# A change to a kernel

A Trainium2 kernel in raw Bass. Each change is traced through the code before it is run; then its result is given, and at the end why.

## The inputs

From the reference program:

~~~python
D_MODEL = 1024
BATCH = 1
SEQ = 256
DEPTH = 2
DEC_BATCH = 8
DEC_SEQ = 8
PAST_LEN = 1024
PAGE_SIZE = 128
H_A = 4
DK_A = 64
DV_A = 128
RET_CHUNK = 128
H_B = 4
DH_B = 64
DIL_PATTERNS = ((128, 1), (512, 4), (2048, 16))
WIN_MAX = 2048
H_C = 4
DQK_C = 32
DV_C = 64
H_X = 4
DH_X = D_MODEL // H_X
N_MEM = 256
D_FF = 2816
N_BUCKETS = 32
MAX_DISTANCE = 128
BLOCK = 128
ROPE_BASE = 10000.0
LN_EPS = 1e-5
RMS_EPS = 1e-6
NEG_INF = -1e30
DEEPNORM_ALPHA = (2 * DEPTH) ** 0.25
DEEPNORM_BETA = (8 * DEPTH) ** -0.25
IN_SPLITS = (H_A * DK_A, H_A * DK_A, H_A * DV_A, H_A * DV_A, H_B * DH_B, H_B * DH_B, H_B * DH_B, H_C * 2 * DQK_C, H_C * 2 * DQK_C, H_C * DV_C)
D_IN = sum(IN_SPLITS)
D_MIX = H_A * DV_A + H_B * DH_B + H_C * DV_C
kernel_name = "hybrid_ret_dilated_diff_step"
~~~

The reference program's inputs, by name, type and shape:

~~~text
x_prompt: float32 [1, 256, 1024]
x_sample: float32 [8, 8, 1024]
mem_prompt: float32 [1, 256, 1024]
cache_diff_k: float32 [80, 2, 128, 4, 64]
cache_diff_v: float32 [80, 2, 128, 4, 64]
cache_win_k: float32 [8, 2, 1024, 4, 64]
cache_win_v: float32 [8, 2, 1024, 4, 64]
state_ret: float32 [8, 2, 4, 64, 128]
cache_mem_k: float32 [8, 2, 256, 4, 256]
cache_mem_v: float32 [8, 2, 256, 4, 256]
page_table: int32 [8, 8]
w_in: float32 [2, 1024, 3072]
w_out: float32 [2, 1024, 1024]
diff_lambda: float32 [2, 4, 32]
diff_subln_g: float32 [2, 64]
rel_bias: float32 [32, 8]
w_xq: float32 [2, 1024, 1024]
w_xk: float32 [2, 1024, 1024]
w_xv: float32 [2, 1024, 1024]
w_xo: float32 [2, 1024, 1024]
ffn1_in: float32 [2, 1024, 5632]
ffn1_out: float32 [2, 2816, 1024]
ffn2_in: float32 [2, 1024, 5632]
ffn2_out: float32 [2, 2816, 1024]
ln_g: float32 [2, 4, 1024]
ln_b: float32 [2, 4, 1024]
~~~

## The kernel

This version passes the check below. Parts that the changes do not touch are left out, as marked.

~~~python
import math
from contextlib import ExitStack
import numpy as np
import concourse.bass as bass
from concourse import mybir
F32 = mybir.dt.float32
F32R = mybir.dt.float32r
I32 = mybir.dt.int32
ALU = mybir.AluOpType
ACT = mybir.ActivationFunctionType
AX = mybir.AxisListType
P = 128
D = 1024
KD = D // P
SEQ, DB, DT = 256, 8, 8
NS = DB * DT
T = SEQ + NS
L = 2
PAST, PAGE = 1024, 128
NPG = PAST // PAGE
F = 2816
NF = F // P
HX = 4
NH = 2 * HX
NBUCKET = 32
WK = 768
OFF = PAST + DT - 1
NU = 1288
# ... lines 29 to 32 left out
XSCALE = 256.0 ** -0.5
RING = 4
SEGMENTS = [("w16", 22), ("w11", 16), ("w16", 32), ("w16", 22), ("w11", 16)]
SLOTS = sum(n for _, n in SEGMENTS)
POS_FFN1, POS_MIX, POS_FFN2 = 0, 38, 70
FFN_SLOTS = NF + 2 * KD
# ... lines 39 to 52 stand in the diff
BATCHES = [{"diff_dec": 3, "win_dec": 2}.get(k, 1) for k, _ in ITEMS]
BEFORE = [sum(BATCHES[:i]) for i in range(NI)]
NB = sum(BATCHES)
DECODE = [k[-3:] == "dec" for k, _ in ITEMS]
PROMPTS = [DECODE[:i + 1].count(False) for i in range(NI)]
SCORES_AT = [0 if d else 3 for d in DECODE]
LAST_IN_CACHE = max(n for k, n in PLACES[0] if k == "win_dec")
def place_of(kind, n):
    return int((kind, n) in PLACES[1])
def transfers(kind, n):
    items = PLACES[place_of(kind, n)]
# ... lines 64 to 70 stand in the diff
    def __init__(self, sem, per_layer, first=0):
        self.sem, self.per_layer, self.first = sem, per_layer, first
    def upto(self, layer, n):
        return layer * self.per_layer + (self.first + n)
def view(ap, dims):
    ap = ap[:]
    return bass.AP(ap.tensor, ap.offset, [list(ap.ap[0])] + [list(d) for d in dims])
def build(nc, a, o):
    ctx = ExitStack()
    with ctx:
# ... lines 81 to 86 left out
        ring = sb("ring", [P, RING, 2048])
# ... lines 88 to 140 left out
        pt = sb("pt", [1, DB * NPG], I32)
        own_first = sb("own_first", [P, 3, 256])
        ps = ctx.enter_context(nc.psum_tensor("ps", [P, 8, 512], F32))
        def part(name, shape, at):
            return nc.alloc_sbuf_tensor_at(name, shape, F32R, offset=at)
# ... lines 146 to 164 left out
        rp = [tflat[:, at:at + 256].rearrange("p (h d) -> p h d", h=8) for at in (0, 256, 768, 1024)]
# ... lines 166 to 211 left out
        w_used = signal("w_used", SLOTS, RING)
        values_ready = [signal(f"values_ready{i}", 16 * value_transfers(*PLACES[i // 2][-1])) for i in range(4)]
        kv_ready = [signal(f"kv_ready{i}", 16 * transfers(*PLACES[i // 2][-1])) for i in range(4)]
# ... lines 215 to 227 left out
        lo_w = signal("lo_w", 2 * FFN_SLOTS)
# ... lines 229 to 258 left out
        s_psum = signal("s_psum", NI)
# ... lines 260 to 264 left out
        o_psum = signal("o_psum", NI)
# ... lines 266 to 305 left out
        def layer_of(ap, l):
            return ap[bass.ds(l, 1)].rearrange("a p c -> (a p) c")
        cflat, rflat = (t[:, :, :].rearrange("p a b -> p (a b)") for t in (cache, ring))
        def entry(kind, n, b2, at, w):
            place, base = (rflat, 4096 * (1 - b2)) if place_of(kind, n) else (cflat, 4096 * b2)
            return place[:, base + at:base + at + w]
        def token_bank(n, g):
            return 3 + (3 * n + g + 3) % 5
        TOKEN_AT = (1536, 0, 512, 1024)
# ... lines 315 to 318 left out
        def after(kind, g):
            return ITEMS.index((kind, g)) + 1
        def half_done(eng, l, q):
            if q % 2:
                eng.wait_ge(w_used.sem, w_used.upto(l, POS_MIX + q // 2 + 1))
                return
            for s, first, before in ((out_psum, H_XO, 4), (qx_psum, H_XQ, 0), (mv_psum, H_MV, 0), (mk_psum, H_MK, 0),
                                     (out_psum, H_OUT, 0), (tm_psum, H_TM, 0), (fm_psum, H_FM, 0)):
# ... lines 327 to 329 left out
        passed = {e: sem(f"passed_{e}") for e in ("sp", "pe", "dve")}
# ... lines 331 to 343 left out
        def _(sp):
# ... lines 345 to 347 left out
            for dst, name, n in ((lamv, "diff_lambda", L * 128), (subg, "diff_subln_g", L * 64)):
                sp.dma_start(view(dst, [[1, n]]), bass.AP(a[name].tensor, 0, [[0, P], [1, n]])).then_inc(small_in, 16)
# ... lines 350 to 354 left out
            sp.dma_start(hank[:, :, :], bass.AP(a["brow"].tensor, OFF - 255, [[1, P], [NU, NH], [1, 256]])).then_inc(hank_in, 16)
            for dst, h0, at, n in ((hank_d, HX, 0, 1032), (hank_w[:, 256:776], 0, 512, 520)):
                src = bass.AP(a["brow"].tensor, h0 * NU + at, [[NU, HX], [1, DT], [1, n]])
                sp.dma_start(dst, src).then_inc(hank_in, 16)
            for h in range(HX):
                src = bass.AP(a["brow"].tensor, h * NU, [[1, DT], [16, 32], [1, 8]])
                sp.dma_start(hank_w[DT * h:DT * h + DT, 0:256], src).then_inc(hank_in, 16)
# ... lines 362 to 367 left out
            sp.wait_ge(const_in, 16 * len(CONSTS + LATE))
            for l in range(L):
                def page_numbers(g):
                    return [nc.values_load_multi_w_load_instructions(
                        pt[0:1, g * (2 * NPG) + b2 * NPG:g * (2 * NPG) + b2 * NPG + NPG], [mybir.EngineType.SP],
# ... lines 373 to 383 stand in the diff
                    sp.dma_start(entry(kind, g, b2, n * part, n), src)\
                        .then_inc(ready[2 * place_of(kind, g) + b2].sem, 16)
                def keys_in(name, kind, g, b2):
# ... lines 387 to 413 stand in the diff
                    if g == 1:
                        for b2 in range(2):
                            sp.wait_ge(w_used.sem, w_used.upto(l, POS_MIX + H_XO // 2 - (0 if b2 else 2)))
                            keys_in("ckv", "cross_dec", g, b2)
                            values_in("ckv", "cross_dec", g, b2)
                        return
                    if g >= 2:
                        sp.wait_ge(s_psum.sem, s_psum.upto(l, after("cross_dec", g - 2)))
                    for b2 in range(2):
                        keys_in("ckv", "cross_dec", g, b2)
                    if g >= 2:
                        sp.wait_ge(xv_psum.sem, xv_psum.upto(l, g - 1))
                    for b2 in range(2):
                        values_in("ckv", "cross_dec", g, b2)
                def outputs_of_projections():
                    sp.wait_ge(fm_done.sem, fm_done.upto(l, 8))
                    sp.wait_ge(tm_dve.sem, tm_dve.upto(l, 9))
                    sp.dma_start(o["fm"][bass.ds(l, 1)].rearrange("a p c t -> (a p) c t"),
# ... lines 432 to 443 stand in the diff
                wait_apart(sp, "sp", st_act.sem, st_act.upto(l, 1))
                sp.dma_start(layer_of(o["s_pro"], l), view(s_pro, [[1, 512]])).then_inc(out_st.sem, 16)
                sp.wait_ge(ya_done.sem, ya_done.upto(l, 1))
                sp.wait_ge(out_prj.sem, out_prj.upto(l, 32))
                sp.dma_start(memT, a["memT"]).then_inc(mem_in.sem, 16)
# ... lines 449 to 462 left out
        def _(pool):
            for l in range(L):
                def load(name, r, at, idx):
                    n = a[name].shape[2]
                    pool.wait_ge(w_used.sem, w_used.upto(l, 1 - RING) + at)
                    pool.dma_start(ring[:, r, 0:n],
                                   a[name][bass.ds(l * (a[name].shape[0] // L) + idx, 1)].rearrange("a p c -> (a p) c")
                                   ).then_inc(w_ready[r].sem, 16)
                HEAD, XO = H_OUT // 2, H_XO // 2
                pos, index = 0, {"w16": 0, "w11": 0}
# ... lines 473 to 479 stand in the diff
                        pool.wait_ge(xv_psum.sem, xv_psum.upto(l, 4))
                    whole = count // RING * RING
                    if whole:
                        with pool.Fori(0, whole // RING) as turn:
                            i = turn * RING
                            for j in range(RING):
                                load(name, (pos + j) % RING, i + (pos + j), i + (index[name] + j))
                    for j in range(whole, count):
                        load(name, (pos + j) % RING, pos + j, index[name] + j)
                    pos += count
                    index[name] += count
        @block.tensor
        def _(pe):
# ... lines 493 to 495 left out
            pe.sem_inc(w_used.sem, RING)
# ... lines 497 to 517 left out
            for l in range(L):
# ... lines 519 to 525 left out
                def ffn_in(u):
                    def chunk(j, i):
                        pe.wait_ge(lo_w.sem, lo_w.upto(l, FFN_SLOTS * u + j + 1) + i)
                        pe.wait_ge(gate_done.sem, gate_done.upto(l, NF * u + j - 1) + i)
                        for half, done in ((0, a_psum), (1, w_used)):
# ... lines 531 to 557 left out
                def project_ffn(u, f):
                    for m in range(KD):
                        if m >= 2:
                            pe.wait_ge(res_done.sem, res_done.upto(l, 8 * u + m - 1))
                        for half in range(2):
                            pe.wait_ge(lo_w.sem, lo_w.upto(l, FFN_SLOTS * f + NF + 2 * m + half + 1))
# ... lines 564 to 571 left out
                            last.then_inc(w_used.sem, 1)
# ... lines 573 to 580 left out
                def chunks(q0, high, low, n, free, even, x_at=None, midway=None, bank0=0, order=range(KD), column_in=None):
                    for m in range(KD):
# ... lines 583 to 587 left out
                        for at, k in enumerate(order):
                            c = slice(k * P, (k + 1) * P)
                            if at == 4 and midway:
# ... lines 591 to 599 left out
                            last = three(ps[:, bank0 + m % 2, 0:n], wh[:, c], wl[:, c], high[:, k, :], low[:, k, :],
                                         at == 0, at == KD - 1)
                        last.then_inc((w_used if m % 2 else even).sem, 1)
                        yield m
                def blocks(q0, high, low, step, groups, count, bank_of, free, even, stacked=None):
                    for n in range(count):
                        for j in range(4):
                            wh, wl = half_slot(q0 + 4 * n + j)
                            for i in range(2):
                                c = slice(512 * i, 512 * i + 512)
                                for g in range(groups):
                                    if j == 0 and i == 0:
                                        free(n, g)
                                    at = (2 * j + i) * step + P * g
                                    xh, xl = high[:, at:at + P], low[:, at:at + P]
# ... lines 615 to 623 left out
                            last.then_inc((w_used if j % 2 else even).sem, 1)
                            yield 4 * n + j
                def project(u, q0):
# ... lines 627 to 629 left out
                    def midway(m):
                        if m:
                            back_to_tokens(u, m - 1)
                        elif u == 1:
# ... lines 634 to 639 left out
                    for _ in chunks(q0, x_high, x_low, T, free, out_psum, midway=midway, order=order, column_in=column_in):
# ... lines 641 to 647 left out
                def back_to_features(u):
                    if u < 3 or l < L - 1:
                        for _ in range(12):
# ... lines 651 to 657 left out
                def projections():
# ... lines 659 to 661 left out
                    for _ in chunks(H_FM, x_high, x_low, T, free, fm_psum, 4):
# ... lines 663 to 667 left out
                    pe.wait_ge(both_low.sem, both_low.upto(l, 1))
                    for t in blocks(H_TM, xh_pad, xl_pad, T, 3, 4, token_bank, bank_read, tm_psum,
                                    lambda k: both[k // 7][:, k % 7, :]):
                        if t == 0:
                            pe.wait_ge(q_built.sem, q_built.upto(l, 1))
# ... lines 673 to 687 stand in the diff
                        if m >= 2:
                            pe.wait_ge(mk_act.sem, mk_act.upto(l, m - 1))
                    for m in chunks(H_MK, mem_high, mem_low, 256, free, mk_psum):
                        if m == 2:
                            pe.wait_ge(norm_dve.sem, norm_dve.upto(l, 6))
                            pe.wait_ge(norm_act.sem, norm_act.upto(l, 6))
                        elif m == 5:
# ... lines 695 to 699 left out
                    def bank_read(n, g):
# ... lines 701 to 703 left out
                        elif g == 0:
                            pe.wait_ge(mk_act.sem, mk_act.upto(l, 8))
                    flat = [t[:, :, :].rearrange("p k t -> p (k t)") for t in (mem_high, mem_low)]
                    for _ in blocks(H_MV, flat[0], flat[1], 256, 2, 2, lambda n, g: 2 - 2 * n + g, bank_read, mv_psum):
                        pass
                def entries_in(kind, n):
                    place = place_of(kind, n)
                    for r in kv_ready[2 * place:2 * place + 2]:
                        pe.wait_ge(r.sem, r.upto(l, 16 * transfers(kind, n)))
                def values_of(kind, n):
                    place = place_of(kind, n)
                    for r in values_ready[2 * place:2 * place + 2]:
                        pe.wait_ge(r.sem, r.upto(l, 16 * value_transfers(kind, n)))
                def scores(i, first):
# ... lines 718 to 720 left out
                    if i < NE or (i < len(MIXER) and DECODE[i] and not before):
                        if i:
                            pe.wait_ge(o_done.sem, o_done.upto(l, min(i, NE)))
                    elif before:
                        s = m_done if kind[:5] != "cross" else e_done
                        pe.wait_ge(s.sem, s.upto(l, before[-1] + 1))
                    if kind == "diff_dec":
                        entries_in(kind, n)
                        for c in range(3):
                            for hp in range(2):
                                for b2 in range(2):
                                    r = 64 * b2 + 32 * hp
                                    rhs = (view(entry(kind, n, b2, 2048 * c + P * hp, 1), [[512, 4], [1, P]])
# ... lines 734 to 736 left out
                    elif kind == "win_dec":
                        entries_in(kind, n)
                        for c, (at, w, bank, col) in enumerate(((0, 512, 0, 0), (512, 256, 1, 0), (0, NS, 1, 256))):
                            for hp in range(2):
                                for b2 in range(2):
                                    r = 64 * b2 + 32 * hp
                                    rhs = entry(kind, n, b2, WK * hp + at, w) if c < 2 else fm[:, 2 + hp, SEQ:T]
                                    last = mm(ps[r:r + 32, b0 + bank, col:col + w], qw[:, hp, 2 * n + b2, :], rhs,
                                              start=True, stop=True)
                    elif kind in ("win_pro", "diff_pro"):
                        maps = 1 if kind == "win_pro" else 2
                        for m in range(maps):
                            r, w = 64 * (n % 2) + 32 * m, 64 // maps
                            q0, k0 = (0, 2) if kind == "win_pro" else (4, 6)
# ... lines 751 to 753 left out
                    elif kind == "cross_dec":
                        entries_in(kind, n)
                        for k in range(4):
                            for hp in range(2):
                                for b2 in range(2):
                                    r, c = 64 * b2 + 32 * hp, 4 * hp + k
                                    last = mm(ps[r:r + 32, b0, 0:256], qc[:, c, 2 * n + b2, :],
                                              entry(kind, n, b2, 256 * c, 256), start=(k == 0), stop=(k == 3))
# ... lines 762 to 766 left out
                    last.then_inc(s_psum.sem, 1)
                def transposes(i, first):
# ... lines 769 to 774 left out
                    for b in range(BATCHES[i]):
# ... lines 776 to 779 left out
                        if kind == "diff_dec":
# ... lines 781 to 785 left out
                        elif kind == "win_dec":
# ... lines 787 to 790 left out
                        elif kind == "cross_dec":
                            for c in range(2):
                                last = tr(ps[:, bank, P * c:P * c + P], p[:, P * c:P * c + P])
                        elif kind == "cross_pro":
# ... lines 795 to 798 left out
                        else:
                            for c in range(3):
                                last = tr(ps[:, bank, P * c:P * c + P], p[:, P * c:P * c + P])
                        last.then_inc(t_psum.sem, 1)
                def values(i, first):
# ... lines 804 to 810 stand in the diff
                    if kind in ("diff_dec", "win_dec"):
                        nk, v0, at, step = (8, 256, 256, 512) if kind == "diff_dec" else (6, 0, 2 * WK, 256)
                        for k in range(nk + 1):
                            for hp in range(2):
                                for b2 in range(2):
# ... lines 816 to 819 left out
                                    else:
                                        lhs, rhs = t[:, P * k + r:P * k + r + 32], \
                                            entry(kind, n, b2, at + step * k + P * hp, P)
                                    last = mm(ps[r:r + 32, value_bank(i), 0:P], lhs, rhs, start=(k == 0), stop=(k == nk))
                    elif kind == "win_pro":
# ... lines 825 to 828 left out
                    elif kind == "diff_pro":
# ... lines 830 to 833 left out
                    elif kind == "cross_dec":
# ... lines 835 to 837 left out
                        for kb in range(2):
                            for hp in range(2):
                                for b2 in range(2):
                                    r = 64 * b2 + 32 * hp
                                    last = mm(ps[r:r + 32, bank, :], t[:, P * kb + r:P * kb + r + 32],
                                              entry(kind, n, b2, 2048 + 1024 * kb + 512 * hp, 512),
# ... lines 844 to 852 left out
                    last.then_inc(o_psum.sem, 1)
                def own_heads(i, first):
# ... lines 855 to 860 left out
                    last.then_inc(o_psum.sem, 1)
                def attention(first, end, before_transposes=None):
                    scores(first, first)
                    for i in range(first, end):
                        if i + 2 == len(MIXER):
                            differential_tokens()
                        if i + 1 < end:
                            scores(i + 1, first)
                        elif end == len(MIXER):
# ... lines 870 to 873 left out
                        if i + 1 == len(MIXER):
                            turn_prompt_tokens()
                        if i > first and ITEMS[i - 1][0] == "cross_dec":
                            own_heads(i - 1, first)
                        values(i, first)
# ... lines 879 to 893 left out
                def turn_prompt_tokens():
                    for b, at in ((0, 0), (1, 256)):
                        for c in range(2):
                            for g in range(2):
                                last = tr(ps[:, b, 256 * c + P * g:256 * c + P * g + P], tmat(0, P, g, at + P * c, P))
                        last.then_inc(rt_psum.sem, 1)
                def retention():
# ... lines 901 to 918 left out
                    for h in range(HX):
                        at = P * h
                        mm(ps[0:NS, 3, at:at + P], aTs[:, h, :], tmat(0, NS, 2, 512 + P * h, P), start=True, stop=False)
                        for g in range(4):
                            last = mm(ps[0:NS, 3, at:at + P], qx[:, h, g, :], s_dec[:, g, h, :], start=False, stop=(g == 3))
# ... lines 924 to 937 left out
                    pe.wait_ge(o_done.sem, o_done.upto(l, len(MIXER)))
# ... lines 939 to 987 left out
        def _(act):
# ... lines 989 to 992 left out
            for l in range(L):
                def high_weights(l, f, s, add=0):
                    pos = (POS_FFN1, POS_FFN2)[f] + s
# ... lines 996 to 998 left out
                    if s >= 2 or (f == 0 and l > 0):
                        act.wait_ge(w_used.sem, w_used.upto(l, pos - 1) + add)
# ... lines 1001 to 1009 left out
                def ffn_gate(u):
# ... lines 1011 to 1022 left out
                    for s in range(NF + 2, FFN_SLOTS):
# ... lines 1024 to 1029 left out
                def high_half(q):
                    pos, place = POS_MIX + q // 2, int(q >= H_XO)
# ... lines 1032 to 1034 left out
                    if q in (H_FM, H_FM + 1):
                        act.wait_ge(w_used.sem, w_used.upto(l, POS_FFN1 + FFN_SLOTS))
                    elif q in (H_OUT, H_OUT + 1):
                        act.wait_ge(st_psum.sem, st_psum.upto(l, 5))
                    elif q not in (H_XO, H_XO + 1):
# ... lines 1040 to 1042 left out
                def norm(u, before=()):
# ... lines 1044 to 1048 left out
                    elif u == 3 and l + 1 < L:
# ... lines 1050 to 1084 left out
                def exponentials(i):
                    kind, n = ITEMS[i]
                    p, st, b0 = prob_of(i), stat[:, i % 2, :], SCORES_AT[i]
                    act.wait_ge(m_done.sem, m_done.upto(l, i + 1))
                    parts = {"diff_dec": [(0, P, 0, PAST + NS)], "win_dec": [(0, P, 0, WK + NS)],
                             "win_pro": [(0, P, 0, 128), (0, P, 128, 256)],
                             "diff_pro": [(0, P, 0, 128), (0, P, 128, 256), (0, P, 384, 128), (0, P, 512, 256)],
                             "cross_dec": [(0, P, 0, 256)], "cross_pro": [(0, P, 0, 256), (0, P, 256, 256)]}[kind]
                    for j, (r0, r1, at, w) in enumerate(parts):
                        cross = kind[:5] == "cross"
                        src = banks(b0, r0, r1, 512)[:, at:at + w] if cross else p[r0:r1, at:at + w]
                        last = fn(p[r0:r1, at:at + w], src, ACT.Exp, bias=st[r0:r1, 4 + j:5 + j],
                                  scale=XSCALE if cross else 1.0, accum_out=st[r0:r1, 8 + j:9 + j])
                    last.then_inc(e_done.sem, 1)
                def copies(i):
                    kind, n = ITEMS[i]
                    t = pT_of(i)
                    for b in range(BATCHES[i]):
                        act.wait_ge(t_psum.sem, t_psum.upto(l, BEFORE[i] + b + 1))
                        bank = turned_bank(i, b)
                        if kind == "diff_dec":
                            last = (fn(t[:, 512 * b:512 * b + 512], ps[:, bank, :], ACT.Copy) if b < 2 else
                                    fn(t[0:NS, 1024:1152], ps[0:NS, bank, 0:P], ACT.Copy))
                        elif kind == "win_dec":
                            if b == 0:
                                last = fn(t[:, 0:512], ps[:, bank, :], ACT.Copy)
                            else:
                                fn(t[:, 512:768], ps[:, bank, 0:256], ACT.Copy)
                                last = fn(t[0:NS, 768:896], ps[0:NS, bank, 256:384], ACT.Copy)
                        else:
                            w = {"cross_dec": 256, "cross_pro": 512}.get(kind, 384)
                            last = fn(t[:, 0:w], ps[:, bank, 0:w], ACT.Copy)
                        last.then_inc(t_done.sem, 1)
                def attention(first, end):
                    exponentials(first)
                    for i in range(first, end):
                        copies(i)
                        if i + 1 < end:
                            exponentials(i + 1)
# ... lines 1124 to 1128 left out
                for m in range(8):
                    high_half(H_FM + m + 2)
                    half_done(act, l, H_FM + m)
                    if m == 0:
                        fn(both[0][:, :, 0:NS], x_high[:, 0:KD - 1, SEQ:T].bitcast(F32), ACT.Copy)
                        fn(both[1][:, :, 0:NS], x_high[:, KD - 1:KD, SEQ:T].bitcast(F32), ACT.Copy).then_inc(both_high.sem, 1)
                    scale = {0: 64 ** -0.5, 2: 32 ** -0.5}.get(m // 2, 1.0)
# ... lines 1136 to 1148 stand in the diff
                    src = ps[:, token_bank(3, g), :] if g < 2 else tmat(0, NS, 2, TOKEN_AT[3], 512)
                    fn(tmat(0, w, g, TOKEN_AT[3], 512), src, ACT.Silu).then_inc(tm_act.sem, 1)
                attention(NE, len(MIXER))
                for b, dst, scale in ((0, qTp, 1.0), (1, kTp, 0.125)):
                    act.wait_ge(rt_psum.sem, rt_psum.upto(l, b + 3))
# ... lines 1154 to 1168 left out
                high_half(H_OUT)
                high_half(H_OUT + 1)
# ... lines 1171 to 1181 left out
                for q in range(H_OUT + 2, H_OUT + 6):
                    high_half(q)
                act.wait_ge(mem_in.sem, mem_in.upto(l, 16))
                for i in range(2):
                    fn(mem_high[:, 4 * i:4 * i + 4, :], memT[:, 4 * i:4 * i + 4, :], ACT.Copy).then_inc(hi_mem.sem, 1)
                    high_half(H_OUT + 6 + i)
# ... lines 1188 to 1196 left out
                attention(len(MIXER), NI)
# ... lines 1198 to 1202 left out
        def _(dve):
# ... lines 1204 to 1249 left out
            for l in range(L):
# ... lines 1251 to 1259 left out
                def low_weights(l, f, s, add=0):
                    pos = (POS_FFN1, POS_FFN2)[f] + s
                    n = 2048 if s < NF else 11 * P
                    dve.wait_ge(hi_w.sem, hi_w.upto(l, FFN_SLOTS * f + s + 1) + add)
                    V.tensor_tensor(w_low[:, pos % 2, 0:n], ring[:, pos % RING, 0:n],
                                    w_high[:, pos % 2, 0:n].bitcast(F32), ALU.subtract).then_inc(lo_w.sem, 1)
                def low_half(q):
                    pos, place = POS_MIX + q // 2, int(q >= H_XO)
                    dve.wait_ge(hi_m.sem, hi_m.upto(l, q + 1))
                    V.tensor_tensor(m_low[place][:, q % 2, :], ring[:, pos % RING, 1024 * (q % 2):1024 * (q % 2) + 1024],
                                    m_high[place][:, q % 2, :].bitcast(F32), ALU.subtract).then_inc(lo_m.sem, 1)
                def low_first(part):
                    c = slice(512 * part, 512 * part + 512)
                    dve.wait_ge(hi_m.sem, hi_m.upto(l, 1))
                    V.tensor_tensor(m_low[0][:, 0, c], ring[:, POS_MIX % RING, c], m_high[0][:, 0, c].bitcast(F32),
# ... lines 1275 to 1280 left out
                def ffn_gate(u, pos0):
                    def chunk(j, i):
                        dve.wait_ge(silu_done.sem, silu_done.upto(l, NF * u + j + 1) + i)
                        dve.wait_ge(w_used.sem, w_used.upto(l, pos0 + j + 1) + i)
                        h, c = gate[:, j % 2:j % 2 + 1, :], bass.ds(i + j, 1)
# ... lines 1286 to 1356 left out
                def ffn_out(f):
                    def ready(m):
# ... lines 1359 to 1362 left out
                        dve.wait_ge(w_used.sem, w_used.upto(l, (POS_FFN1, POS_FFN2)[f] + NF + 2 * m + 2))
                    def after(m):
                        if m < KD - 1:
                            low_weights(l, f, NF + 2 * m + 3)
# ... lines 1367 to 1369 left out
                def token_major(n, g):
                    half_done(dve, l, H_TM + 4 * n + 3)
                    if g < 2:
                        V.tensor_copy(tmat(0, P, g, TOKEN_AT[n], 512), ps[:, token_bank(n, g), :]).then_inc(tm_dve.sem, 1)
                    else:
                        decode_rows(n).then_inc(tm_dve.sem, 1)
# ... lines 1376 to 1406 left out
                def maxima(i):
                    kind, n = ITEMS[i]
                    p, st, b0 = prob_of(i), stat[:, i % 2, :], SCORES_AT[i]
                    if kind[:5] != "cross":
                        wait_apart(dve, "dve", s_psum.sem, s_psum.upto(l, i + 1))
                    else:
                        dve.wait_ge(s_psum.sem, s_psum.upto(l, i + 1))
                    def add_max(r1, at, w, src, bias, j):
                        return V.tensor_tensor_reduce(out=p[0:r1, at:at + w], in0=src, in1=bias, scale=1.0, scalar=LOW,
                                                      op0=ALU.add, op1=ALU.max, accum_out=st[0:r1, j:j + 1])
                    if kind in ("diff_dec", "win_dec"):
                        r1, w, past, new = (P, PAST, bias_dd, bias_dn) if kind == "diff_dec" else (P, WK, bias_wd, bias_wn)
                        add_max(r1, 0, w, banks(b0, 0, r1, w), past[:], 0)
                        link(add_max(r1, w, NS, banks(b0, 0, r1, w + NS)[:, w:w + NS], new[:, n, :], 1))
                        V.tensor_reduce(st[0:r1, 4:5], st[0:r1, 0:2], AX.X, ALU.max, negate=True).then_inc(m_done.sem, 1)
                    elif kind in ("win_pro", "diff_pro"):
                        h = n if kind == "win_pro" else HX + n
                        maps = 1 if kind == "win_pro" else 2
                        for m in range(maps):
                            add_max(P, 384 * m, 128, ps[:, b0 + m, 0:128], bias_pro[:, h, 128:256], 2 * m)
                            last = add_max(P, 384 * m + 128, 256, ps[:, b0 + m, 128:384], bias_pro[:, h, :], 2 * m + 1)
                        link(last)
                        V.tensor_scalar(st[:, 4:4 + 2 * maps], st[:, 0:2 * maps], -1.0, None, ALU.mult)\
                            .then_inc(m_done.sem, 1)
                    else:
                        r1, k = (P, 1) if kind == "cross_dec" else (P, 2)
                        link(V.tensor_reduce(st[0:r1, 0:k], ps[0:r1, b0, 0:256 * k].rearrange("p (a b) -> p a b", a=k),
                                             AX.X, ALU.max))
                        V.tensor_scalar(st[0:r1, 4:4 + k], st[0:r1, 0:k], -XSCALE, None, ALU.mult).then_inc(m_done.sem, 1)
                def turn(i):
                    return DECODE[:i].count(True) % 4
                def normalise(i):
                    kind, n = ITEMS[i]
                    p, st = prob_of(i), stat[:, i % 2, :]
                    dve.wait_ge(e_done.sem, e_done.upto(l, i + 1))
                    r1, k = {"diff_dec": (P, 1), "win_dec": (P, 1), "win_pro": (P, 2), "diff_pro": (P, 4),
                             "cross_dec": (P, 1), "cross_pro": (P, 2)}[kind]
                    if DECODE[i]:
                        w = weights[:, turn(i):turn(i) + 1]
                        link(V.reciprocal(w, st[:, 8:9]))
                        if kind == "diff_dec":
                            link(V.tensor_tensor(w, w, sign, ALU.mult))
                        return
                    link(V.reciprocal(st[0:r1, 12:12 + k], st[0:r1, 8:8 + k]))
                    if kind == "diff_pro":
                        link(V.tensor_scalar(st[:, 14:16], st[:, 14:16], neglam, None, ALU.mult))
                    parts = [(0, 256), (256, 256)] if kind == "cross_pro" else [(0, 128), (128, 256)]
                    for j, (at, w) in enumerate(parts):
                        last = V.tensor_scalar(p[0:r1, at:at + w], p[0:r1, at:at + w], st[0:r1, 12 + j:13 + j], None, ALU.mult)
                    if kind == "diff_pro":
                        link(last)
                        for j, (at, w) in enumerate(parts):
                            last = V.scalar_tensor_tensor(p[:, at:at + w], p[:, 384 + at:384 + at + w], st[:, 14 + j:15 + j],
                                                          p[:, at:at + w], ALU.mult, ALU.add)
                    last.then_inc(p_done.sem, 1)
                def outputs(i):
                    kind, n = ITEMS[i]
                    weight = weights[:, turn(i):turn(i) + 1]
                    dve.wait_ge(o_psum.sem, o_psum.upto(l, i + 1))
                    if kind == "diff_dec":
                        last = V.scalar_tensor_tensor(view(own_d[n], [[P, 2], [1, P]]),
                                                      view(ps[:, value_bank(i), 0:1], [[0, 2], [1, P]]),
                                                      weight, view(heads_d, [[P, 2], [1, P]]), ALU.mult, ALU.mult)
                    elif kind == "win_dec":
                        last = V.scalar_tensor_tensor(view(own_w[n], [[P, 2], [1, P]]), view(ps[:, 7, 0:1], [[0, 2], [1, P]]),
                                                      weight, view(heads_w, [[P, 2], [1, P]]), ALU.mult, ALU.mult)
                    elif kind == "win_pro":
                        r = 64 * (n % 2)
                        last = V.tensor_copy(ob[r:r + 64, 4 + n // 2, 0:256], ps[r:r + 64, 7, 0:256])
                    elif kind == "diff_pro":
                        last = V.tensor_copy(ytok[:, 0:2, 512 + 64 * n:576 + 64 * n],
                                             ps[:, 7, 0:128].rearrange("p (g e) -> p g e", g=2))
                    else:
                        if kind == "cross_dec":
                            c, t = None, slice(SEQ + 16 * n, SEQ + 16 * n + 16)
                        else:
                            c, t = slice(2 * n, 2 * n + 2), slice(0, SEQ)
                        if kind == "cross_dec":
                            out = view(ps[:, 7, 0:1], [[16, 2], [32, 4], [1, 16]])
                        else:
                            out = view(ps[:, 7, 0:1], [[256, 2], [1, 256]])
                        if kind == "cross_dec":
                            hi, lo = (view(x[:, 0, t], [[4 * T, 2], [T, 4], [1, 16]]) for x in (x_high, x_low))
                        else:
                            hi, lo = x_high[:, c, t], x_low[:, c, t]
                        link(V.tensor_copy(hi, out))
                        last = V.tensor_tensor(lo, out, hi.bitcast(F32), ALU.subtract)
                    last.then_inc(o_done.sem, 1)
# ... lines 1495 to 1500 left out
                def attention(first, end):
                    maxima(first)
                    normalise(first)
                    for i in range(first, end):
# ... lines 1505 to 1516 left out
                        if ITEMS[i][0] == "cross_dec":
                            own_heads(i)
                        else:
                            outputs(i)
                        if i + 1 < end:
                            normalise(i + 1)
# ... lines 1523 to 1538 left out
                def retention():
# ... lines 1540 to 1589 left out
                    low_half(H_OUT)
                    low_half(H_OUT + 1)
# ... lines 1592 to 1607 left out
                def between_out(m):
                    low_half(H_OUT + m + 2)
# ... lines 1610 to 1614 left out
                def memory():
                    for m in range(12):
                        if m:
                            low_half(H_MK + 2 + m)
# ... lines 1619 to 1622 left out
                    for n in range(2):
# ... lines 1624 to 1626 left out
                        for q in (H_MV + 6, H_MV + 7, H_XQ) if n == 0 else (H_XQ + 1,):
                            low_half(q)
                def between_xo(m):
                    if m < 6:
                        low_half(H_XO + m + 2)
                    elif m == 6:
# ... lines 1633 to 1642 left out
                V.tensor_copy(cur[:], params[:, bass.ds(l, 1), :].rearrange("p a c -> p (a c)"))
                V.tensor_copy(curg[:], subg[:, bass.ds(l, 1), :].rearrange("p a c -> p (a c)")).then_inc(cur_done.sem, 1)
                wait_apart(dve, "dve", cur_done.sem, cur_done.upto(l, 1))
                ffn_gate(0, POS_FFN1)
                if l == 0:
                    dve.wait_ge(const_in, 16 * len(CONSTS + LATE))
                ready, after = ffn_out(0)
                norm(0, 0.5, ready, lambda: low_first(0), after)
                for q in range(H_FM + 1, H_FM + 3):
                    low_half(q)
# ... lines 1653 to 1655 left out
                for q in range(H_FM + 3, H_TM + 2):
                    low_half(q)
                spread_queries()
                low_half(H_TM + 2)
                maxima(0)
# ... lines 1661 to 1684 stand in the diff
                norm(1, 1.0, square_out(H_OUT), memory, between_out)
                V.memset(view(tok[:, 0, 0:1], [[1, 2048]]), 0.0).then_inc(qc_zero.sem, 1)
                for q in range(H_XQ + 2, H_XO):
                    low_half(q)
                attention(len(MIXER), NI)
                norm(2, 1.0, square_out(H_XO), after=between_xo)
# ... lines 1691 to 1693 left out
                ready, after = ffn_out(1)
                norm(3, 0.5, ready, after=after)
                assert step[0] == DVE_STEPS, step[0]
def constants():
# ... lines 1698 to 1721 left out
    b2, pair = r // 64, r % 64 // 32
    own = {"d": r % 64 // 16, "w": np.where(r % 32 // 16 == pair, r % 32 // DT, -1)}
    token = DT * (2 * np.arange(4)[None] + b2[:, None]) + (r % DT)[:, None]
    for kind, head in own.items():
# ... lines 1726 to 1760 left out
def kernel(**inputs):
    import concourse.bacc as _bacc
    from concourse.bass_utils import run_bass_kernel_spmd as _run
    x = {k: np.asarray(v) for k, v in inputs.items()}
# ... lines 1765 to 1798 left out
    a["dkv"] = np.concatenate([dk, x["cache_diff_v"].reshape(n, L, PAGE, 256)], 3)
# ... lines 1800 to 1808 left out
    a = {k: np.ascontiguousarray(v) for k, v in a.items()}
    ins = {k: nc.dram_tensor(f"in_{k}", v.shape, mybir.dt.from_np(v.dtype), kind="ExternalInput").ap()
           for k, v in a.items()}
    ins["brow"] = nc.dram_tensor("bias_rows", [NH, NU], F32, kind="Internal").ap()
    shapes = {"x": [P, KD, T], "fm": [L, P, 2, 2 * T], "tm": [L, P, 3, 512], "s_pro": [L, 64, 512],
              "s_dec": [L, P, 2048], "mk": [L, P, 2048], "mv": [L, P, 2048]}
    outs = {k: nc.dram_tensor(f"out_{k}", s, F32, kind="ExternalOutput").ap() for k, s in shapes.items()}
    build(nc, ins, outs)
    r = _run(nc, [{f"in_{k}": v for k, v in a.items()}], core_ids=[0]).results[0]
# ... lines 1818 to 1833 left out
~~~

## The check

Each version is built for the chip and then run in the instruction-level simulator with its race detector on. The run must end, and the outputs must be finite and agree with the reference within bounds. A version can fail by a data race, a semaphore race, a deadlock, NaN or inf, wrong values, a read of memory that it has not written, or a refusal by the build. The simulator fills memory that was never written with NaN and refuses most reads of bytes that still belong to an earlier tile.

## Change 1, to the kernel above

~~~diff
--- before.py
+++ after.py
@@ -39,14 +39,15 @@
 HALVES = 2 * (POS_FFN2 - POS_MIX)
 H_FM, H_TM, H_OUT, H_MK, H_MV, H_XQ, H_XO = 0, 8, 24, 32, 40, 48, 56
 assert SLOTS % RING == 0
-EARLY = [("diff_dec", 0), ("diff_dec", 1)]
-MIXER = EARLY + [("win_pro", 0), ("win_pro", 1), ("diff_dec", 2), ("win_pro", 2), ("diff_pro", 0), ("diff_dec", 3),
-                 ("win_pro", 3), ("win_dec", 0), ("diff_pro", 1), ("win_dec", 1), ("diff_pro", 2), ("win_dec", 2),
-                 ("diff_pro", 3), ("win_dec", 3)]
+EARLY = [("diff_dec", 0), ("diff_dec", 1), ("diff_dec", 2)]
+MIXER = EARLY + [("win_pro", 0), ("win_dec", 0), ("win_pro", 1), ("diff_dec", 3), ("win_pro", 2), ("win_dec", 1),
+                 ("win_pro", 3), ("diff_pro", 0), ("win_dec", 2), ("diff_pro", 1), ("diff_pro", 2), ("diff_pro", 3),
+                 ("win_dec", 3)]
 NE = len(EARLY)
-PLACES = [[("diff_dec", 0), ("diff_dec", 1), ("diff_dec", 3), ("win_dec", 1), ("win_dec", 3), ("cross_dec", 0),
+PLACES = [[("diff_dec", 0), ("diff_dec", 1), ("diff_dec", 2), ("win_dec", 0), ("win_dec", 1), ("cross_dec", 0),
            ("cross_dec", 2)],
-          [("diff_dec", 2), ("win_dec", 0), ("win_dec", 2), ("cross_dec", 1), ("cross_dec", 3)]]
+          [("diff_dec", 3), ("win_dec", 2), ("win_dec", 3), ("cross_dec", 1), ("cross_dec", 3)]]
+APART = [("diff_dec", 1), ("diff_dec", 2)] + [(k, n) for k in ("win_dec", "cross_dec") for n in range(4)]
 CROSS = [(k, g) for g in range(4) for k in ("cross_dec", "cross_pro")]
 ITEMS = MIXER + CROSS
 NI = len(ITEMS)
@@ -64,7 +65,7 @@
     return sum(NPG if k == "diff_dec" else 1 for k, _ in items[:items.index((kind, n)) + 1])
 def value_transfers(kind, n):
     items = PLACES[place_of(kind, n)]
-    return sum(k != "diff_dec" for k, _ in items[:items.index((kind, n)) + 1])
+    return sum((k, m) in APART and (NPG if k == "diff_dec" else 1) for k, m in items[:items.index((kind, n)) + 1])
 DVE_STEPS = 95
 CHUNK_DECAY = [float(np.float32(np.exp(DT * np.log1p(-2.0 ** (-5.0 - h))))) for h in range(HX)]
 class Signal:
@@ -373,11 +374,12 @@
                         min_val=0, max_val=a["dkv"].shape[0] - 1,
                         skip_runtime_bounds_check_because="a page table holds numbers of pages of its cache")[1]
                         for b2 in range(2)]
-                def pages(numbers, g, b2):
+                def pages(numbers, g, b2, at=0, w=512):
                     for pg in range(NPG):
-                        src = a["dkv"][bass.ds(numbers[b2][pg], 1), l:l + 1].rearrange("a b p c -> (a b p) c")
-                        sp.dma_start(entry("diff_dec", g, b2, 512 * pg, 512), src)\
-                            .then_inc(kv_ready[2 * place_of("diff_dec", g) + b2].sem, 16)
+                        src = a["dkv"][bass.ds(numbers[b2][pg], 1), l:l + 1, :, at:at + w].rearrange("a b p c -> (a b p) c")
+                        ready = values_ready if at else kv_ready
+                        sp.dma_start(entry("diff_dec", g, b2, 512 * pg + at, w), src)\
+                            .then_inc(ready[2 * place_of("diff_dec", g) + b2].sem, 16)
                 def part_of_entry(name, kind, g, b2, part, ready):
                     n = a[name].shape[3] // 2
                     src = a[name][l:l + 1, 2 * g + b2:2 * g + b2 + 1, :, n * part:n * part + n].rearrange("a b p c -> (a b p) c")
@@ -387,27 +389,37 @@
                     part_of_entry(name, kind, g, b2, 0, kv_ready)
                 def values_in(name, kind, g, b2):
                     part_of_entry(name, kind, g, b2, 1, values_ready)
-                def diff_pair(g):
+                def first_pair():
+                    numbers = page_numbers(0)
+                    sp.wait_ge(w_used.sem, w_used.upto(l, POS_FFN1 + FFN_SLOTS))
+                    for b2 in range(2):
+                        pages(numbers, 0, b2)
+                def early_pair(g):
                     numbers = page_numbers(g)
+                    sp.wait_ge(s_psum.sem, s_psum.upto(l, after("diff_dec", g - 1)))
                     for b2 in range(2):
-                        if g == 0 and b2 == 0:
-                            sp.wait_ge(w_used.sem, w_used.upto(l, POS_FFN1 + FFN_SLOTS))
-                        elif g == 2:
-                            sp.wait_ge(w_used.sem, w_used.upto(l, POS_MIX + H_OUT // 2 - (0 if b2 else 2)))
-                        elif b2 == 0:
-                            sp.wait_ge(o_psum.sem, o_psum.upto(l, after("diff_dec", 0 if g == 1 else 1)))
-                        pages(numbers, g, b2)
-                def win_pair(g):
-                    if g < 2:
-                        sp.wait_ge(o_psum.sem, o_psum.upto(l, after("diff_dec", g + 2)))
-                    else:
-                        sp.wait_ge(s_psum.sem, s_psum.upto(l, after("win_dec", g - 2)))
+                        pages(numbers, g, b2, 0, 256)
+                    sp.wait_ge(o_psum.sem, o_psum.upto(l, after("diff_dec", g - 1)))
+                    for b2 in range(2):
+                        pages(numbers, g, b2, 256, 256)
+                def last_pages(numbers, b2):
+                    sp.wait_ge(w_used.sem, w_used.upto(l, POS_MIX + H_OUT // 2 - (0 if b2 else 2)))
+                    pages(numbers, 3, b2)
+                def win_keys(g):
                     for b2 in range(2):
                         keys_in("wkv", "win_dec", g, b2)
-                    if g >= 2:
-                        sp.wait_ge(o_psum.sem, o_psum.upto(l, after("win_dec", g - 2)))
+                def win_values(g):
                     for b2 in range(2):
                         values_in("wkv", "win_dec", g, b2)
+                def win_behind_pages(g, page_item):
+                    sp.wait_ge(o_psum.sem, o_psum.upto(l, after("diff_dec", page_item)))
+                    win_keys(g)
+                    win_values(g)
+                def win_behind_win(g):
+                    sp.wait_ge(s_psum.sem, s_psum.upto(l, after("win_dec", g - 1)))
+                    win_keys(g)
+                    sp.wait_ge(o_psum.sem, o_psum.upto(l, after("win_dec", g - 1)))
+                    win_values(g)
                 def cross_pair(g):
                     if g == 0:
                         sp.wait_ge(o_psum.sem, o_psum.upto(l, after("win_dec", LAST_IN_CACHE)))
@@ -432,12 +444,18 @@
                                  view(fm[:, 2, 0:1], [[4 * T, 2], [1, 2 * T]])).then_inc(out_prj.sem, 16)
                     sp.dma_start(o["tm"][bass.ds(l, 1)].rearrange("a p g c -> (a p) g c"),
                                  view(tmat(0, P, 0, 1536, 1), [[2048, 3], [1, 512]])).then_inc(out_prj.sem, 16)
-                for g in range(4):
-                    diff_pair(g)
+                first_pair()
+                early_pair(1)
+                early_pair(2)
+                numbers = page_numbers(3)
+                last_pages(numbers, 0)
+                win_behind_pages(0, 2)
+                last_pages(numbers, 1)
                 outputs_of_projections()
                 sp.dma_start(view(s_dec, [[1, 2048]]), layer_of(a["state"], l)).then_inc(st_in.sem, 16)
-                for g in range(4):
-                    win_pair(g)
+                win_behind_win(1)
+                win_behind_pages(2, 3)
+                win_behind_win(3)
                 cross_pair(0)
                 sp.wait_ge(st_dve.sem, st_dve.upto(l, 4))
                 sp.dma_start(layer_of(o["s_dec"], l), view(s_dec, [[1, 2048]])).then_inc(out_st.sem, 16)
@@ -473,7 +491,7 @@
                 for name, count in (("w16", 22), ("w11", 16), ("w16", RING), ("w16", HEAD - RING), ("w16", XO - HEAD),
                                     ("w16", 1), ("w16", 3), ("w16", 22), ("w11", 16)):
                     if pos == POS_MIX + HEAD:
-                        pool.wait_ge(o_psum.sem, o_psum.upto(l, after("win_dec", 2)))
+                        pool.wait_ge(o_psum.sem, o_psum.upto(l, after("win_dec", 3)))
                     elif pos == POS_MIX + XO:
                         pool.wait_ge(s_psum.sem, s_psum.upto(l, after("cross_dec", 3)))
                     elif pos == POS_MIX + XO + 1:
@@ -673,15 +691,21 @@
                             scores(0, 0)
                         elif t == 2:
                             transposes(0, 0)
-                        elif t == 5:
+                        elif t == 4:
                             pe.wait_ge(tm_dve.sem, tm_dve.upto(l, 3))
                             values(0, 0)
-                        elif t == 12:
+                        elif t == 6:
                             scores(1, 0)
+                        elif t == 8:
+                            transposes(1, 0)
+                        elif t == 9:
+                            values(1, 0)
+                        elif t == 11:
+                            scores(2, 0)
+                        elif t == 13:
+                            transposes(2, 0)
                         elif t == 14:
-                            transposes(1, 0)
-                        elif t == 15:
-                            values(1, 0)
+                            values(2, 0)
                 def memory():
                     pe.wait_ge(lo_mem.sem, lo_mem.upto(l, 2))
                     def free(m):
@@ -804,7 +828,7 @@
                     kind, n = ITEMS[i]
                     t = pT_of(i)
                     pe.wait_ge(t_done.sem, t_done.upto(l, BEFORE[i] + BATCHES[i]))
-                    if kind in ("win_dec", "cross_dec"):
+                    if (kind, n) in APART:
                         values_of(kind, n)
                     if i > first and kind != "cross_dec":
                         pe.wait_ge(o_done.sem, o_done.upto(l, i))
@@ -1136,13 +1160,10 @@
                     fn(fm[:, m, :], ps[:, m % 2, 0:T], ACT.Copy, scale=scale).then_inc(fm_done.sem, 1)
                 for j in range(2, 16):
                     high_half(H_TM + j)
-                    if j == 2:
-                        exponentials(0)
-                    elif j == 4:
-                        copies(0)
-                    elif j == 14:
-                        exponentials(1)
-                copies(1)
+                    if j in (2, 8, 13):
+                        exponentials((2, 8, 13).index(j))
+                    elif j in (4, 10, 15):
+                        copies((4, 10, 15).index(j))
                 act.wait_ge(tm_sum.sem, tm_sum.upto(l, 1))
                 for g in range(3):
                     w = min(P, T - P * g)
@@ -1661,24 +1682,35 @@
                 low_half(H_TM + 3)
                 low_half(H_TM + 4)
                 normalise(0)
-                for n in range(3):
-                    token_major(n, 0)
-                    low_half(H_TM + 4 * n + 5)
-                    token_major(n, 1)
-                    token_major(n, 2)
-                    if n < 2:
-                        low_half(H_TM + 4 * n + 6)
-                        if n == 0:
-                            outputs(0)
-                        low_half(H_TM + 4 * n + 7)
-                        low_half(H_TM + 4 * n + 8)
+                token_major(0, 0)
+                low_half(H_TM + 5)
+                token_major(0, 1)
+                token_major(0, 2)
+                low_half(H_TM + 6)
+                outputs(0)
+                low_half(H_TM + 7)
+                low_half(H_TM + 8)
+                maxima(1)
+                token_major(1, 0)
+                low_half(H_TM + 9)
+                token_major(1, 1)
+                token_major(1, 2)
+                low_half(H_TM + 10)
+                normalise(1)
+                low_half(H_TM + 11)
+                outputs(1)
+                low_half(H_TM + 12)
+                token_major(2, 0)
+                low_half(H_TM + 13)
+                maxima(2)
+                token_major(2, 1)
+                token_major(2, 2)
                 low_half(H_TM + 14)
-                maxima(1)
+                normalise(2)
                 low_half(H_TM + 15)
-                normalise(1)
+                outputs(2)
                 half_done(dve, l, H_TM + 15)
                 decode_rows(3).then_inc(tm_sum.sem, 1)
-                outputs(1)
                 attention(NE, len(MIXER))
                 retention()
                 y_low_parts()
~~~

### Trace

1. Hunks in order:
   - EARLY gains `("diff_dec", 2)`, so NE = 3. MIXER and PLACES are reordered and APART is added.
   - `value_transfers` counts the APART items, which changes the `values_ready` totals.
   - `pages` takes a column range and picks its semaphore.
   - The SP pair loaders are rewritten (cache, ring, waits on `s_psum`, `o_psum`, `w_used`), and the SP main order changes.
   - Pool's wait before slot POS_MIX+12 becomes win_dec 3.
   - PE places three early items among the H_TM blocks, and `values` waits for APART items.
   - ACT runs exponentials at j = 2, 8, 13 and copies at j = 4, 10, 15.
   - DVE's token section is unrolled with three early items.

2. Counts. Place 0 `transfers` give 8, 16, 24, 25, 26, 27, 28. `value_transfers` give 0, 8, 16, 17, 18, 19, 20, since a False term adds 0. Place 1 gives 8, 9, 10, 11, 12 and 0, 1, 2, 3, 4. `first_pair` issues w=512 with at=0, so eight increments per b2 go to `kv_ready` and none to values. `early_pair` issues eight key parts to `kv_ready` and eight value parts (at=256) to `values_ready`. diff_dec 3 uses only `kv_ready`. Every total matches what the signals were declared with.

3. Can the split pages overwrite live bytes? Diff scores read `2048 * c + P * hp` with step 512, which is columns 0 to 255 of each page. Values read `256 + 512*k + P*hp`, columns 256 to 511. Key writes of pair 1 follow `s_psum` after diff_dec 0, and its value writes follow `o_psum`. The two halves are disjoint, so both are covered. PE waits `entries_in` (16·16 for pair 1) before the scores and `values_of` (8·16) before the values. No increment of pair 2 can meet these, because its parts are issued only after the scores or values of pair 1.

4. Ring half for diff_dec 3: b2=0 sits at base 4096, slots 2 and 3. Its wait is `w_used` POS_MIX+10 = 48, and positions 46 and 47 are slots 2 and 3. b2=1 waits for 50, and positions 48 and 49 are slots 0 and 1. Pool refills from position 50 only after the values of win_dec 3. The last ring user before the H_OUT weights is now win_dec 3, so the changed Pool wait is the right one.

5. Remaining cache and ring tenants:
   - win_dec 0 waits `o_psum` of diff_dec 2, and win_dec 2 waits that of diff_dec 3.
   - win_dec 1 and win_dec 3 go behind win_dec 0 and win_dec 2, in the same place. Keys wait for scores and values wait for values.
   - LAST_IN_CACHE is now 1, so cross_dec 0 waits for win_dec 1, the last mixer tenant of the cache.

6. Does SP's order block? `last_pages(numbers, 0)` needs 48, reached after half t=11. `win_behind_pages(0, 2)` needs diff_dec 2 values at t=14, whose data was issued earlier. `last_pages(numbers, 1)` needs t=15. No PE step up to t=15 needs anything SP issues after these, so SP is not in a cycle. Sixteen page numbers are live at once, as for one pair before.

7. Three-engine walk, item 0. PE scores at t=0; DVE maxima follow low H_TM+2; ACT exponentials run at j=2. PE transposes at t=2 and ACT copies at j=4, which needs only half 2 used. PE values at t=4 wait `tm_dve` 3. DVE reaches `token_major(0, 2)` after low 5, needing hi 5 and so half 3 used. All are earlier than t=4's wait, and `outputs(0)` then runs.

8. Item 1. `scores(1)` at t=6 waits `o_done` 1, given before low 7. `maxima(1)` comes after low 8, so PE can reach t=6. ACT stops at j=8 for `m_done` 2, then does hi 9. DVE's low 9 follows `maxima(1)`. PE block n=2 at t=8 uses banks 7, 3, 4, and bank 4 was last read by `token_major(1, 0)`, which precedes low 9. `values(1)` at t=9 needs copies after hi 10, and hi 10 needs half 8 used. `outputs(1)` follows low 11, and hi 11 needs half 9 used. No cycle.

9. Item 2. `scores(2)` at t=11 waits `o_done` 2, already given. DVE does `token_major(2, 0)`, low 13, `maxima(2)`; hi 13 precedes the j=13 exponentials. PE t=12 uses banks 5, 6, 7, with the last reader of bank 7 being `token_major(2, 0)`. t=13 transposes, hi 15 precedes the j=15 copies and needs only half 13 used, and t=14 does values. `outputs(2)` follows low 15. This closes as well.

10. Banks of early values: could their bank meet n=2's banks 7, 3, 4 at t=9? The body of `value_bank` is left out. The printed `scores` makes each early item wait `o_done` of the one before, and diff scores occupy banks 0 to 2, which is consistent with early values being there and clear of token banks 3 to 7. Nothing printed contradicts this.

11. Item 3 is win_pro scored in bank 3. Previously `maxima(1)` stood after `token_major(2, 1)`, which read that bank; now `maxima(2)` stands before it. Does another line order the read before PE's write? PE's halves 14 and 15 wait for lows issued by DVE after `token_major(2, 2)`. The Trainium skill's PSUM page describes the DVE queue as strict FIFO, and PE consumes completed low increments issued behind these reads. `tm_dve` completion is also needed for SP. The order is carried by lo_m 15.

12. win_dec 0 is now item 4. Its scores in banks 0 and 1 are DECODE, and if no decode precedes it in this attention it waits `o_done` min(4, 3) = 3, covering `outputs(2)`. `turn(i)` runs 0, 1, 2, 3, then 0 for diff_dec 3, long after weight 0 was used. `own_w[0]` is written sooner than before; its placement lines are left out. `own_first` has three 256-wide tiles, which is room for three early outputs.

13. `differential_tokens` triggers at i=14, still diff_pro 3, with win_dec 3 still last. Numbers of each kind are unchanged, so DVE_STEPS = 95 is undisturbed by the moved maxima, normalise and outputs calls. Each `token_major`, `low_half` 5 to 15 and `decode_rows(3)` occurs once.

14. Weighing: no printed line fails. The riskiest new access is the key part of pages written under values still being read, closed by the disjoint column ranges and `s_psum.upto(l, after("diff_dec", g - 1))`. Remaining doubt lies in unprinted bank and `own_w` placements. A pass is forecast.

Verdict before the run: it passes the check (chance of passing: 71 in 100).

### Result

The version passed the check. It also gave the right result on a Trainium2 chip.

## Why change 1 passed

A near version failed with a data race:

~~~text
RaceCondition: Single-core race (core 0)
WRITE(ring) without proper synchronization with prior op WRITE(ring) that updates kv_ready2 to 160, but this WRITE only waited on kv_ready2 >= 144. Both are SDMA packets (numbered per (queue, engine) ring, over the whole run, in the order their producers registered them): prior is packets on HWDGE queue of SP (qSPDynamicHW) engines 0,1,2,3,4,5,6,7,8,9,10,11,12,13,14,15 (#147 on engine 0); current is packets on SWDGE queue 0 (qPoolDynamic) engines 0,1,2,3,4,5,6,7,8,9,10,11,12,13,14,15 (#50 on engine 0): different DMA queues, and nothing but a waited semaphore orders packets across queues. Remed [cut]
[cut]
~~~

From that version to this one:

~~~diff
--- before.py
+++ after.py
@@ -492,5 +492,5 @@
                                     ("w16", 1), ("w16", 3), ("w16", 22), ("w11", 16)):
                     if pos == POS_MIX + HEAD:
-                        pool.wait_ge(o_psum.sem, o_psum.upto(l, after("win_dec", 2)))
+                        pool.wait_ge(o_psum.sem, o_psum.upto(l, after("win_dec", 3)))
                     elif pos == POS_MIX + XO:
                         pool.wait_ge(s_psum.sem, s_psum.upto(l, after("cross_dec", 3)))
~~~

The easiest place to break is the hand-over of the ring from attention entries to weights. The new `PLACES` puts `("diff_dec", 3)`, `("win_dec", 2)` and `("win_dec", 3)` in place 1, which `entry` maps to the ring. `win_behind_win(3)` therefore writes there last in the mixer.

The counts for `kv_ready2` (place 1, b2 = 0) are 8, 9 and 10 transfers, or 128, 144 and 160 in layer 0. The near version's message names exactly this: the prior write takes `kv_ready2` to 160, the keys of win_dec 3, while Pool's ring write was ordered only behind 144, the keys of win_dec 2. Those keys start at 4096 and, at 2 * WK = 1536 columns, lie in slot 2, and Pool resumes at position 50, slot 2.

The one line that differs is the cure. With `after("win_dec", 3)`, Pool waits for an `o_psum` increment. PE reaches it only after `entries_in` waited for 160 and `values_of` for the value half, and after its value matmuls read the entry. The rule comes from the message: only a waited semaphore orders packets across queues. The DMA page agrees.

The split pages are safe as well. Keys use columns 0 to 255 behind `s_psum`, and values use 256 to 511 behind `o_psum` with their own `values_ready` counts.

The trace in hindsight. The forecast was right. Step 4 decided it: it identified win_dec 3 as the last ring user and matched Pool's wait before position 50 to it. Step 2's recounted totals, 10 for win_dec 3 against 9 for win_dec 2, are the 160 and 144 of the near version's message. The last step called the split key writes the riskiest access, although the near run broke at Pool's wait.

Step 10 rested on the unprinted `value_bank`, and step 12 on the unprinted `before` and placement of `own_w`. The checker run settles these doubts for the simulator, and the correct chip result shows no harm in the run made there.

To carry over. When items that borrow a weight ring are reordered or moved between places, find the last item now in the ring and check that the refilling queue waits for that item's final read of the slot being refilled, not for the last borrower of the old order.
